# A change to a kernel

A Trainium2 kernel in Tile. Each change is traced through the code before it is run; then its result is given, and at the end why.

## The reference

~~~python
import jax, jax.numpy as jnp
from jax import lax
import numpy as np
D_MODEL = 1024
BATCH = 1
SEQ = 1024
DEPTH = 1
GLA_HEADS = 4
GLA_DK = 64
GLA_DV = 128
GLA_RANK = 16
GLA_TAU = 16.0
GLA_CHUNK = 64
SGU_GROUPS = 4
SGU_DC = 128
SGU_CHUNK = 128
D_FF = 4 * D_MODEL
EPS = 1e-6
GLA_QK = GLA_HEADS * GLA_DK
GLA_V = GLA_HEADS * GLA_DV
SGU_W = SGU_GROUPS * SGU_DC
D_MIX = GLA_V + SGU_W
IN_SIZES = (GLA_QK, GLA_QK, GLA_V, GLA_V, GLA_RANK, GLA_RANK, SGU_W, SGU_W)
D_IN = GLA_QK * 2 + GLA_V * 2 + GLA_RANK * 2 + SGU_W * 2
SPLIT_POINTS = (GLA_QK, 2 * GLA_QK, 2 * GLA_QK + GLA_V, 2 * GLA_QK + 2 * GLA_V,
                2 * GLA_QK + 2 * GLA_V + GLA_RANK, 2 * GLA_QK + 2 * GLA_V + 2 * GLA_RANK,
                2 * GLA_QK + 2 * GLA_V + 2 * GLA_RANK + SGU_W)
kernel_name = "hybrid_gla_sgu_encoder"
def rmsnorm(x, g):
    xf = x.astype(jnp.float32)
    y = xf * lax.rsqrt(jnp.mean(xf * xf, axis=-1, keepdims=True) + EPS)
    return (y * g.astype(jnp.float32)).astype(x.dtype)
def gla_one_direction(q, k, v, log_a, strict):
    B, S, H, K = q.shape
    V = v.shape[-1]
    C = GLA_CHUNK
    N = S // C
    q = q.reshape(B, N, C, H, K)
    k = k.reshape(B, N, C, H, K)
    v = v.reshape(B, N, C, H, V)
    b = jnp.cumsum(log_a.reshape(B, N, C, H, K), axis=2)
    b_mid = b[:, :, C // 2:C // 2 + 1]
    q_in = q * jnp.exp(b - b_mid)
    k_in = k * jnp.exp(b_mid - b)
    scores = jnp.einsum('bnchk,bnjhk->bnhcj', q_in, k_in)
    idx = jnp.arange(C)
    mask = (idx[:, None] > idx[None, :]) if strict else (idx[:, None] >= idx[None, :])
    scores = jnp.where(mask, scores, 0.0)
    o_intra = jnp.einsum('bnhcj,bnjhv->bnchv', scores, v)
    b_last = b[:, :, -1]
    kv = jnp.einsum('bnchk,bnchv->bnhkv', k * jnp.exp(b_last[:, :, None] - b), v)
    def step(state, inp):
        dec, kv_n = inp
        return dec[..., None] * state + kv_n, state
    init = jnp.zeros((B, H, K, V), q.dtype)
    _, s_in = lax.scan(step, init, (jnp.moveaxis(jnp.exp(b_last), 1, 0), jnp.moveaxis(kv, 1, 0)))
    s_in = jnp.moveaxis(s_in, 0, 1)
    o_inter = jnp.einsum('bnchk,bnhkv->bnchv', q * jnp.exp(b), s_in)
    return (o_intra + o_inter).reshape(B, S, H, V)
def gla_mixer(q, k, v, g, a_f, a_b, w_a2_f, b_a_f, w_a2_b, b_a_b, norm_g):
    B, S, _ = q.shape
    f32 = jnp.float32
    q = q.astype(f32).reshape(B, S, GLA_HEADS, GLA_DK) * (GLA_DK ** -0.5)
    k = k.astype(f32).reshape(B, S, GLA_HEADS, GLA_DK)
    v = v.astype(f32).reshape(B, S, GLA_HEADS, GLA_DV)
    log_a_f = (jax.nn.log_sigmoid(a_f.astype(f32) @ w_a2_f.astype(f32) + b_a_f.astype(f32)) / GLA_TAU
               ).reshape(B, S, GLA_HEADS, GLA_DK)
    log_a_b = (jax.nn.log_sigmoid(a_b.astype(f32) @ w_a2_b.astype(f32) + b_a_b.astype(f32)) / GLA_TAU
               ).reshape(B, S, GLA_HEADS, GLA_DK)
    o_f = gla_one_direction(q, k, v, log_a_f, False)
    flip = lambda t: jnp.flip(t, axis=1)
    o_b = flip(gla_one_direction(flip(q), flip(k), flip(v), flip(log_a_b), True))
    o = o_f + o_b
    o = o * lax.rsqrt(jnp.mean(o * o, axis=-1, keepdims=True) + EPS) * norm_g.astype(f32)
    return o.reshape(B, S, GLA_V) * jax.nn.silu(g.astype(f32))
def sgu_mixer(u, v, norm_g, w_s, b_s):
    B, S, _ = u.shape
    f32 = jnp.float32
    N = S // SGU_CHUNK
    v = v.astype(f32).reshape(B, N, SGU_CHUNK, SGU_GROUPS, SGU_DC)
    v = v * lax.rsqrt(jnp.mean(v * v, axis=-1, keepdims=True) + EPS) * norm_g.astype(f32)
    mixed = jnp.einsum('gpq,bnqgc->bnpgc', w_s.astype(f32), v) + b_s.astype(f32).T[:, :, None]
    return u.astype(f32) * mixed.reshape(B, S, SGU_W)
def setup_inputs(seed: int = 0) -> dict:
    key = jax.random.key(seed)
    ks = jax.random.split(key, 20)
    nrm = lambda k, shape, s: jax.random.normal(k, shape, jnp.float32) * s
    L = DEPTH
    return {
        "x": nrm(ks[0], (BATCH, SEQ, D_MODEL), 1.0),
        "norm_mix_g": 1.0 + nrm(ks[1], (L, D_MODEL), 0.02),
        "w_in": nrm(ks[2], (L, D_MODEL, D_IN), D_MODEL ** -0.5),
        "w_a2_fwd": nrm(ks[3], (L, GLA_RANK, GLA_QK), GLA_RANK ** -0.5),
        "b_a_fwd": 1.5 + nrm(ks[4], (L, GLA_QK), 1.0),
        "w_a2_bwd": nrm(ks[5], (L, GLA_RANK, GLA_QK), GLA_RANK ** -0.5),
        "b_a_bwd": 1.5 + nrm(ks[6], (L, GLA_QK), 1.0),
        "gla_norm_g": 1.0 + nrm(ks[7], (L, GLA_HEADS, GLA_DV), 0.02),
        "sgu_norm_g": 1.0 + nrm(ks[8], (L, SGU_GROUPS, SGU_DC), 0.02),
        "w_s": nrm(ks[9], (L, SGU_GROUPS, SGU_CHUNK, SGU_CHUNK), SGU_CHUNK ** -0.5),
        "b_s": 1.0 + nrm(ks[10], (L, SGU_GROUPS, SGU_CHUNK), 0.1),
        "w_out": nrm(ks[11], (L, D_MIX, D_MODEL), D_MIX ** -0.5),
        "norm_mlp_g": 1.0 + nrm(ks[12], (L, D_MODEL), 0.02),
        "w_mlp1": nrm(ks[13], (L, D_MODEL, D_FF), D_MODEL ** -0.5),
        "w_mlp2": nrm(ks[14], (L, D_FF, D_MODEL), D_FF ** -0.5),
        "final_norm_g": 1.0 + nrm(ks[15], (D_MODEL,), 0.02),
    }
def reference(x, norm_mix_g, w_in, w_a2_fwd, b_a_fwd, w_a2_bwd, b_a_bwd, gla_norm_g,
              sgu_norm_g, w_s, b_s, w_out, norm_mlp_g, w_mlp1, w_mlp2, final_norm_g):
    for l in range(DEPTH):
        h = rmsnorm(x, norm_mix_g[l])
        z = h @ w_in[l]
        q, k, v, g, a_f, a_b, su, sv = jnp.split(z, SPLIT_POINTS, axis=-1)
        o_gla = gla_mixer(q, k, v, g, a_f, a_b, w_a2_fwd[l], b_a_fwd[l],
                          w_a2_bwd[l], b_a_bwd[l], gla_norm_g[l]).astype(x.dtype)
        o_sgu = sgu_mixer(jax.nn.gelu(su, approximate=False), jax.nn.gelu(sv, approximate=False),
                          sgu_norm_g[l], w_s[l], b_s[l]).astype(x.dtype)
        x = x + jnp.concatenate([o_gla, o_sgu], axis=-1) @ w_out[l]
        h = rmsnorm(x, norm_mlp_g[l])
        x = x + jnp.square(jax.nn.relu(h @ w_mlp1[l])) @ w_mlp2[l]
    return rmsnorm(x, final_norm_g)
_first_inputs = setup_inputs
def setup_inputs(seed=0):
    import zlib
    import numpy as np
    out = dict(_first_inputs(seed))
    spreads = {}
    factors = {}
    for name, (base, spread) in spreads.items():
        noise = np.random.default_rng([zlib.crc32(name.encode()), seed]).standard_normal(out[name].shape)
        drawn = base * np.exp(spread * noise) if base else spread * noise
        out[name] = __import__('jax').numpy.asarray(drawn.astype(out[name].dtype))
    for name, factor in factors.items():
        out[name] = (out[name] * factor).astype(out[name].dtype)
    return out
_narrow_inputs = setup_inputs
def setup_inputs(seed=0):
    out = dict(_narrow_inputs(seed))
    wider = {'gla_norm_g': 8.98, 'sgu_norm_g': 8.66, 'norm_mlp_g': 4.05, 'final_norm_g': 3.2}
    for name, times in wider.items():
        mean = out[name].mean()
        out[name] = (mean + times * (out[name] - mean)).astype(out[name].dtype)
    return out
_drawn_inputs = setup_inputs
def setup_inputs(seed=0):
    import zlib
    import numpy as np
    out = dict(_drawn_inputs(seed))
    spreads = {}
    factors = {}
    for name, (base, spread) in spreads.items():
        noise = np.random.default_rng([zlib.crc32(name.encode()), seed]).standard_normal(out[name].shape)
        drawn = base * np.exp(spread * noise) if base else spread * noise
        out[name] = __import__('jax').numpy.asarray(drawn.astype(out[name].dtype))
    for name, factor in factors.items():
        out[name] = (out[name] * factor).astype(out[name].dtype)
    return out
~~~

## The kernel

This version passes the check below. Parts that the changes do not touch are left out, as marked.

~~~python
from contextlib import ExitStack
import concourse.bass as bass
import concourse.tile as tile
from concourse import mybir
from concourse._compat import with_exitstack
F32 = mybir.dt.float32
F32R = mybir.dt.float32r
U8 = mybir.dt.uint8
BF16 = mybir.dt.bfloat16
AF = mybir.ActivationFunctionType
ALU = mybir.AluOpType
AX = mybir.AxisListType
P = 128
S = 1024
D = 1024
NT = S // P
KT = D // P
H = 4
EPS = 1e-6
FF = 4096
NFF = FF // P
HP = 400
G1, G2, GG, GS = 0, 8, 16, 20
# ... lines 24 to 49 left out
):
    nc = tc.nc
    tiny = ctx.enter_context(tc.tile_pool(name="sm", bufs=1))
    pool = ctx.enter_context(tc.tile_pool(name="sb", bufs=1))
    psum = ctx.enter_context(tc.tile_pool(name="ps", bufs=1, space=bass.MemoryType.PSUM))
    cnt = [0]
    def sb(tag, bufs, shape=(P, 512), dt=F32):
        cnt[0] += 1
        home = tiny if tag in ("sm", "rso", "r3") else pool
        return home.tile(list(shape), dt, tag=tag, bufs=bufs, name=f"{tag}{cnt[0]}")
    def one(name, shape, dt=F32):
        return tiny.tile(list(shape), dt, tag=name, bufs=1, name=name)
    def bank(tag, bufs=4):
        cnt[0] += 1
        return psum.tile([P, 512], F32, tag=tag, bufs=bufs, name=f"{tag}{cnt[0]}")
    table = {"last": None, "logexp": False}
    def in_table_order(ins):
        if table["last"] is not None:
            tc.add_manual_dep(
                ins.ins,
                table["last"].ins.name,
                mybir.DependencyInfo(mybir.DependencyClass.NoSync, mybir.DependencyReason.DATA),
                reason="table order",
            )
        table["last"] = ins
    def act(out, in_, func, **kw):
        logexp = func in (AF.Exp, AF.Ln)
        if logexp and not table["logexp"]:
            in_table_order(nc.scalar.preload_act_table_set("natural_log_exp_and_others"))
        table["logexp"] = logexp
        in_table_order(nc.scalar.activation(out=out, in_=in_, func=func, **kw))
    def pf():
        return bank("pf")
    def pg():
        return bank("pg")
    def mm(o, lhsT, rhs, start, stop, more=False):
        tc.keep_in_program_order(
            nc.tensor.matmul(out=o, lhsT=lhsT, rhs=rhs, start=start, stop=stop, skip_group_check=more)
        )
    def transp(o, i):
        tc.keep_in_program_order(nc.tensor.transpose(out=o, in_=i, identity=cid))
    def v3(ap, a):
        return ap.rearrange("p (a b) -> p a b", a=a)
    def bcast_in(ap, n):
        return ap[:, None, :].broadcast_to([ap.shape[0], n, ap.shape[1]])
    def bcast_out(ap, n):
        return ap[:, :, None].broadcast_to([ap.shape[0], ap.shape[1], n])
    def split(src, hi, lo, scale=None):
        if scale is None:
            nc.scalar.copy(out=hi, in_=src)
            return nc.vector.tensor_tensor(out=lo, in0=src, in1=hi.bitcast(F32), op=ALU.subtract)
        else:
            nc.scalar.activation(out=hi, in_=src, func=AF.Copy, scale=scale)
            nc.vector.scalar_tensor_tensor(
                out=lo, in0=src, scalar=scale, in1=hi.bitcast(F32), op0=ALU.mult, op1=ALU.subtract
            )
    def wpiece(src):
        with tc.high_priority(offset=HP):
            raw = sb("wr", 2)
            nc.sync.dma_start(out=raw, in_=src)
            hi, lo = sb("wh", 3, dt=F32R), sb("wl", 3, dt=F32R)
            split(raw, hi, lo)
        return hi, lo
    cid, cuf, cub = one("ident", [P, P]), one("cuf", [P, P]), one("cub", [P, P])
    ccols = one("cols", [P, 24])
    one("pad", [P, 8])
    warm = sb("tmp", 2)
    nc.gpsimd.memset(warm, 0.0)
    nc.scalar.copy(out=one("wact", [P, 8]), in_=warm[:, 0:8])
    wps = pg()
    for i in range(2):
        mm(wps, warm[:, :P], warm, True, True)
    mm(wps[:, :P], warm[:, :P], warm[:, :P], True, True)
    nc.sync.dma_start(out=ccols, in_=cols)
    xh = {}
    xl = {}
    wvp = []
    for k in range(KT):
        for hf in range(2):
            raw = sb("qk", 8)
            a, b = sb("xa", 16, dt=F32R), sb("xb", 16, dt=F32R)
            g = ccols[:, G1 + k : G1 + k + 1]
            xh[k, hf], xl[k, hf] = a, b
            if k == 0 and hf == 0:
                wraw = sb("wr", 2)
                whi, wlo = sb("wh", 3, dt=F32R), sb("wl", 3, dt=F32R)
                h0, h1 = slice(0, 256), slice(256, 512)
                nc.sync.dma_start(out=raw[:, h0], in_=xT[0, :, h0])
                nc.sync.dma_start(out=wraw, in_=wv[0])
                nc.sync.dma_start(out=raw[:, h1], in_=xT[0, :, h1])
                nc.vector.tensor_copy(out=whi, in_=wraw)
                split(raw[:, h0], a[:, h0], b[:, h0], g)
                nc.vector.tensor_tensor(out=wlo, in0=wraw, in1=whi.bitcast(F32), op=ALU.subtract)
                split(raw[:, h1], a[:, h1], b[:, h1], g)
                wvp.append((whi, wlo))
            else:
                nc.sync.dma_start(out=raw, in_=xT[k, :, hf * 512 : hf * 512 + 512])
                split(raw, a, b, g)
                if hf == 0:
                    wvp.append(wpiece(wv[k]))
    nc.sync.dma_start(out=cid, in_=ident)
    nc.sync.dma_start(out=cuf, in_=cumf)
    nc.sync.dma_start(out=cub, in_=cumb)
    mkf = one("mkf", [P, P], U8)
    nc.vector.tensor_scalar(out=mkf, in0=cuf, scalar1=16.0, scalar2=None, op0=ALU.mult)
    mkb = one("mkb", [P, P], U8)
    nc.vector.scalar_tensor_tensor(out=mkb, in0=cub, scalar=16.0, in1=cid, op0=ALU.mult, op1=ALU.subtract)
    mhalf = one("mhalf", [P, 32])
    nc.gpsimd.memset(mhalf, -0.5)
    def rsqrt_mean(dst, ss, n, count):
        nc.gpsimd.tensor_scalar(out=dst, in0=ss, scalar1=1.0 / count, scalar2=EPS, op0=ALU.mult, op1=ALU.add)
        nc.gpsimd.tensor_tensor(out=dst, in0=dst, in1=mhalf[:, :n], op=ALU.pow)
    def kouter(pieces, ts, banks, k, last):
        hi, lo = pieces
        for i, t in enumerate(ts):
            c = slice((t % 4) * P, (t % 4) * P + P)
            a, b = xh[k, t // 4][:, c], xl[k, t // 4][:, c]
            mm(banks[i], a, hi, k == 0, False)
            mm(banks[i], a, lo, False, False)
            mm(banks[i], b, hi, False, k == last)
    vb = [pf() if t % 2 == 0 else pg() for t in range(NT)]
    for k in range(KT):
        kouter(wvp[k], range(NT), vb, k, KT - 1)
    ss = one("ss", [P, 16])
    for t in range(NT):
        for hf in range(2):
            raw = sb("qk", 8)
            nc.sync.dma_start(out=raw, in_=xn[t, :, hf * 512 : hf * 512 + 512])
            nc.scalar.activation(out=raw, in_=raw, func=AF.Square, accum_out=ss[:, hf * 8 + t : hf * 8 + t + 1])
    rs1 = one("rs1", [P, 8])
    nc.vector.tensor_tensor(out=rs1, in0=ss[:, 0:8], in1=ss[:, 8:16], op=ALU.add)
    rsqrt_mean(rs1, rs1, 8, D)
    rs2 = one("rs2", [P, 8])
    nc.vector.tensor_tensor(out=rs2, in0=rs1, in1=rs1, op=ALU.mult)
    V = sb("V", 2, [P, 8, 4, P])
    for t in range(NT):
        src = v3(vb[t], 4)
        sc = rs2[:, t : t + 1]
        if t % 2 == 0:
            nc.scalar.activation(out=V[:, t], in_=src, func=AF.Copy, scale=sc)
        else:
            nc.vector.tensor_scalar(out=V[:, t], in0=src, scalar1=sc, scalar2=None, op0=ALU.mult)
    R = sb("R", 1, [P, S])
    for hf in range(2):
        rb = pg()
        for i in range(4):
            t = hf * 4 + i
            mm(rb[:, i * P : i * P + P], rs1[:, t : t + 1].broadcast_to([P, P]), cid, True, True)
        nc.scalar.copy(out=R[:, hf * 512 : hf * 512 + 512], in_=rb)
    w2s = sb("k", 6, dt=F32R)
    A = [sb("k", 6, dt=F32R) for hf in range(2)]
    cba = sb("k", 6)
    nc.sync.dma_start(out=cba, in_=ba.broadcast_to([P, 512]))
    raw = sb("wr", 2)
    nc.sync.dma_start(out=raw, in_=wa2)
    nc.scalar.copy(out=w2s, in_=raw)
    nc.vector.tensor_tensor(out=w2s[64:96], in0=raw[64:96], in1=w2s[64:96].bitcast(F32), op=ALU.subtract)
    wac = []
    raw = sb("wr", 2)
# ... lines 209 to 219 left out
        for hf in range(2):
            mm(ab[hf], w, xh[k, hf], k == 0, False)
            mm(ab[hf], w, xl[k, hf], False, k == KT - 1)
    for hf in range(2):
        tmp = sb("sg", 2)
        nc.vector.tensor_tensor(out=tmp, in0=ab[hf], in1=R[:, hf * 512 : hf * 512 + 512], op=ALU.mult)
        nc.scalar.copy(out=A[hf], in_=tmp)
        nc.vector.tensor_tensor(out=A[hf][32:64], in0=tmp[32:64], in1=A[hf][32:64].bitcast(F32), op=ALU.subtract)
    def proj(src, done):
        banks = [pf(), pf()]
        for p in range(2):
            hi, lo = wpiece(src[p])
            for hf in range(2):
                for kk in range(4):
                    k = p * 4 + kk
                    a, b = hi[:, kk * P : kk * P + P], lo[:, kk * P : kk * P + P]
                    mm(banks[hf], a, xh[k, hf], k == 0, False)
                    mm(banks[hf], a, xl[k, hf], False, False)
                    mm(banks[hf], b, xh[k, hf], False, k == KT - 1)
                if p == 1:
                    done(banks[hf], hf)
                yield
    q2, k2 = {}, {}
    def qk_evac(dst, i):
        def done(ps, hf):
            r = R[:, hf * 512 : hf * 512 + 512]
            for j in range(2):
                t = sb("qk", 8)
                own = slice(64 * j, 64 * j + 64)
                oth = slice(64 - 64 * j, 128 - 64 * j)
                with tc.high_priority(offset=HP):
                    if dst is k2:
                        nc.scalar.copy(out=t[own], in_=ps[own])
                    else:
                        nc.vector.tensor_tensor(out=t[own], in0=ps[own], in1=r[own], op=ALU.mult)
                nc.scalar.copy(out=t[oth], in_=t[own])
                dst[2 * i + j, hf] = t
        return done
    la = {}
    def gate(h, hf):
        pt = pg()
        for i in range(4):
# ... lines 262 to 266 left out
        m = sb("tmp", 2)
# ... lines 268 to 273 left out
    lo64, hi64 = slice(0, 64), slice(64, 128)
    X, qd, Pm, dec = {}, {}, {}, {}
    qin, kin, kd, on = {}, {}, {}, {}
    def st_cum(h, hf):
        l = la[h, hf]
        pb = pg()
        for i in range(4):
            c = slice(i * P, i * P + P)
            mm(pb[0:64, c], l[:, i * P : i * P + 64], cuf, True, True)
            mm(pb[64:128, c], l[:, i * P + 64 : i * P + P], cub, True, True)
        b3 = v3(pb, 8)
        sm = sb("sm", 4, [P, 3, 8])
        nc.vector.tensor_copy(out=sm[lo64, 0], in_=b3[lo64, :, 32])
        nc.vector.tensor_copy(out=sm[hi64, 0], in_=b3[hi64, :, 31])
        nc.vector.tensor_copy(out=sm[lo64, 2], in_=b3[lo64, :, 63])
        nc.vector.tensor_copy(out=sm[hi64, 2], in_=b3[hi64, :, 0])
        ki, qi = sb("kin", 2), sb("qin", 2)
        nc.vector.tensor_tensor(out=v3(ki, 8), in0=b3, in1=bcast_out(sm[:, 0], 64), op=ALU.subtract)
        nc.vector.tensor_tensor(out=sm[:, 1], in0=sm[:, 2], in1=sm[:, 0], op=ALU.subtract)
        act(out=qi, in_=ki, func=AF.Exp)
        act(out=ki, in_=ki, func=AF.Exp, scale=-1.0)
        act(out=sm, in_=sm, func=AF.Exp)
        dec[h, hf] = sm
        nc.vector.scalar_tensor_tensor(
            out=qi, in0=qi, scalar=0.125, in1=q2[h, hf], op0=ALU.mult, op1=ALU.mult
        )
        nc.vector.tensor_tensor(out=ki, in0=ki, in1=k2[h, hf], op=ALU.mult)
        qin[h, hf], kin[h, hf] = qi, ki
        d = sb("kd", 1)
        nc.vector.tensor_tensor(out=v3(d, 8), in0=v3(ki, 8), in1=bcast_out(sm[:, 1], 64), op=ALU.mult)
        kd[h, hf] = d
        qq = sb("qd", 4)
        nc.vector.tensor_tensor(out=v3(qq, 8), in0=v3(qi, 8), in1=bcast_out(sm[:, 0], 64), op=ALU.mult)
        qd[h, hf] = qq
    def st_score(h, hf):
        pm = sb("P", 4)
        nc.gpsimd.memset(pm, 0.0)
        p3 = v3(pm, 4)
        for rows, mk in ((lo64, mkf), (hi64, mkb)):
            sc = pg()
            for i in range(4):
                for j, r in ((0, lo64), (1, hi64)):
                    c = slice(i * P + j * 64, i * P + j * 64 + 64)
                    mm(sc[r, i * 64 : i * 64 + 64], kin[h, hf][rows, c], qin[h, hf][rows, c], True, True)
            for r in (lo64, hi64):
                nc.vector.copy_predicated(p3[r, :, r], bcast_in(mk[r, r], 4), sc[r, 0:256].rearrange("p (a b) -> p a b", a=4))
        Pm[h, hf] = pm
    kn = {}
    def st_tr(h, hf):
        kt = pg()
        for i in range(4):
            c = slice(i * P, i * P + P)
            transp(kt[:, c], kd[h, hf][:, c])
        kn[h, hf] = sb("kn", 2)
        nc.scalar.copy(out=kn[h, hf], in_=kt)
    def st_kv(h, hf):
        if hf == 0:
            X[h] = sb("X", 2, [P, 16, P])
            nc.gpsimd.memset(X[h][0:64, 0, :], 0.0)
            nc.gpsimd.memset(X[h][64:128, 15, :], 0.0)
        x = X[h]
        sm = dec[h, hf]
        kv = [pg(), pg()]
        for i in range(4):
            c = slice(i * P, i * P + P)
            for j, r in ((0, lo64), (1, hi64)):
                mm(kv[j][:, c], kn[h, hf][r, c], V[r, hf * 4 + i, h, :], True, True)
        n0 = hf * 8
        for j in range(2):
            src = v3(kv[j], 4)[hi64]
            if n0 + j == 0:
                nc.scalar.copy(out=x[hi64, 1:6:2, :], in_=src[:, 1:4])
            else:
                nc.scalar.copy(out=x[hi64, n0 + j - 1 : n0 + j + 6 : 2, :], in_=src)
        for i in range(8):
            n = n0 + i
            if n < 15:
                nc.vector.scalar_tensor_tensor(
                    out=x[lo64, n + 1, :], in0=x[lo64, n, :], scalar=sm[lo64, 2, i : i + 1],
                    in1=v3(kv[i % 2], 4)[lo64, i // 2], op0=ALU.mult, op1=ALU.add,
                )
        if hf == 1:
            for n in range(14, 0, -1):
                nc.vector.scalar_tensor_tensor(
                    out=x[hi64, n - 1, :], in0=x[hi64, n, :], scalar=dec[h, n // 8][hi64, 2, n % 8 : n % 8 + 1],
                    in1=x[hi64, n - 1, :], op0=ALU.mult, op1=ALU.add,
                )
    def st_attend(h, hf):
        po = pg()
        for i in range(4):
            c = slice(i * P, i * P + P)
            t = hf * 4 + i
            mm(po[:, c], Pm[h, hf][:, c], V[:, t, h, :], True, False)
            for j in range(2):
                r = slice(j * 64, j * 64 + 64)
                mm(po[r, c], qd[h, hf][:, i * P + j * 64 : i * P + j * 64 + 64], X[h][:, 2 * t + j, :], False, True)
        o = sb("tmp", 2)
        rs = sb("rso", 2, [P, 8])
        for i in range(4):
            c = slice(i * P, i * P + P)
            nc.scalar.activation(out=o[:, c], in_=po[:, c], func=AF.Square, accum_out=rs[:, i : i + 1])
        rsqrt_mean(rs[:, 4:8], rs[:, 0:4], 4, P)
        nc.vector.tensor_tensor(out=v3(o, 4), in0=v3(po, 4), in1=bcast_out(rs[:, 4:8], P), op=ALU.mult)
        on[h, hf] = o
    def st_out(h, hf):
        ot = pg()
        for i in range(4):
            c = slice(i * P, i * P + P)
            transp(ot[:, c], on[h, hf][:, c])
        nc.scalar.activation(
            out=V[:, hf * 4 : hf * 4 + 4, h, :], in_=v3(ot, 4), func=AF.Copy, scale=ccols[:, GG + h : GG + h + 1]
        )
    cws = sb("k", 6)
    nc.sync.dma_start(out=cws, in_=wsT)
    cbs = sb("k", 6)
    nc.sync.dma_start(out=cbs, in_=bs.broadcast_to([P, 512]))
    SV = sb("V", 2, [P, 8, 4, P])
    rsv = one("rsv", [P, 2, 32])
    def sgu_v(hf):
        banks = [pf() for _ in range(4)]
        for k in range(KT):
            kouter(wpiece(wsv[k]), range(hf * 4, hf * 4 + 4), banks, k, KT - 1)
            if k < KT - 1:
                yield
        for i in range(4):
            t = hf * 4 + i
            act(out=SV[:, t], in_=v3(banks[i], 4), func=AF.Gelu, scale=rs1[:, t : t + 1])
        for i in range(4):
            t = hf * 4 + i
            junk = sb("sg", 2)
            nc.scalar.activation(out=v3(junk, 4), in_=SV[:, t], func=AF.Square)
            nc.vector.tensor_reduce(out=rsv[:, 0, t * 4 : t * 4 + 4], in_=v3(junk, 4), op=ALU.add, axis=AX.X)
        n = slice(hf * 16, hf * 16 + 16)
        rsqrt_mean(rsv[:, 1, n], rsv[:, 0, n], 16, P)
        for i in range(4):
            t = hf * 4 + i
            for g in range(4):
                n = t * 4 + g
                nc.scalar.activation(out=SV[:, t, g, :], in_=SV[:, t, g, :], func=AF.Copy, scale=rsv[:, 1, n : n + 1])
        yield
    def sgu_mix(hf, g):
        mx = pg()
        for i in range(4):
            mm(mx[:, i * P : i * P + P], SV[:, hf * 4 + i, g, :], cws[:, g * P : g * P + P], True, True)
        nc.vector.scalar_tensor_tensor(
            out=SV[:, hf * 4 : hf * 4 + 4, g, :], in0=v3(mx, 4), scalar=ccols[:, GS + g : GS + g + 1],
            in1=bcast_in(cbs[:, g * P : g * P + P], 4), op0=ALU.mult, op1=ALU.add,
        )
    def gated(dst, j, func):
        def done(ps, hf):
            t = sb("sg", 2)
            nc.vector.tensor_tensor(out=t, in0=ps, in1=R[:, hf * 512 : hf * 512 + 512], op=ALU.mult)
            act(out=t, in_=t, func=func)
            d = dst[:, hf * 4 : hf * 4 + 4, j, :]
            nc.vector.tensor_tensor(out=d, in0=d, in1=v3(t, 4), op=ALU.mult)
        return done
    def stream():
        yield from proj(wq[0], qk_evac(q2, 0))
        yield from proj(wk[0], qk_evac(k2, 0))
        yield from sgu_v(0)
        yield from proj(wq[1], qk_evac(q2, 1))
        yield from sgu_v(1)
        yield from proj(wk[1], qk_evac(k2, 1))
        yield from proj(wg[0], gated(V, 0, AF.Silu))
        for g in range(4):
            yield from proj(wsu[g], gated(SV, g, AF.Gelu))
        for h in range(1, H):
            yield from proj(wg[h], gated(V, h, AF.Silu))
    ev = []
    for h in range(H):
        for hf in range(2):
            u = 2 * h + hf
            b0 = 7 + 6 * u
            for off, fn in ((-3, gate), (0, st_cum), (3, st_score), (4, st_tr), (5, st_kv)):
                ev.append((b0 + off, fn, h, hf))
            b1 = 7 + 6 * (2 * h + 1) + 10
            ev.append((b1 + hf, st_attend, h, hf))
            ev.append((b1 + 3 + hf, st_out, h, hf))
    for g in range(4):
        ev.append((21 + g, lambda hf, g: sgu_mix(hf, g), 0, g))
        ev.append((33 + g, lambda hf, g: sgu_mix(hf, g), 1, g))
    ev.sort(key=lambda e: e[0])
    pos = 0
    for _ in stream():
        pos += 1
        while ev and ev[0][0] <= pos:
            _, fn, h, hf = ev.pop(0)
            fn(h, hf)
    for _, fn, h, hf in ev:
        fn(h, hf)
    mh, ml = {}, {}
    for src, base in ((SV, 4), (V, 0)):
        for j in range(4):
            for hf in range(2):
                a, b = sb("xa", 16, dt=F32R), sb("xb", 16, dt=F32R)
                split(src[:, hf * 4 : hf * 4 + 4, j, :], v3(a, 4), v3(b, 4))
                mh[base + j, hf], ml[base + j, hf] = a, b
    less = [("la", 3)] * 3 + [("qk", 8)] * 8 + [("qin", 2)] * 2 + [("kin", 2)] * 2
    less += [("P", 4)] * 4 + [("qd", 4)] * 4 + [("kd", 1)]
    homes = less + ["X"] * 8 + ["V"] * 16 + [("xb", 16)] * 8
    big = {"X": [], "V": []}
    def xc_tile():
        home = homes.pop(0)
        if isinstance(home, tuple):
            return sb(*home, dt=F32R)
        n = {"X": 4, "V": 8}[home]
        if not big[home]:
            t = sb(home, 2, [P, n, 512], F32R)
            big[home] = [t[:, i] for i in range(n)]
        return big[home].pop(0)
    def sub(out, a, b, eng=None):
        (eng or nc.vector).tensor_tensor(out=out, in0=a, in1=b, op=ALU.subtract)
    def add(out, a, b, eng=None):
        (eng or nc.vector).tensor_tensor(out=out, in0=a, in1=b, op=ALU.add)
    dram = ctx.enter_context(tc.tile_pool(name="dr", bufs=1, space=bass.MemoryType.DRAM))
    x2n = dram.tile([NT, P, D], F32, name="x2n", tag="x2n", bufs=1)
    x2t = {}
    def x2_natural(d):
        for hf in range(2):
            tp = pg()
            for i in range(4):
                c = slice(i * P, i * P + P)
                transp(tp[:, c], x2t[d, hf][:, c])
            st = sb("tmp", 2)
            nc.scalar.copy(out=st, in_=tp)
            nc.sync.dma_start(
                out=x2n[hf * 4 : hf * 4 + 4, :, d * P : d * P + P].rearrange("t p c -> p t c"), in_=v3(st, 4)
            )
    XC = {n: {} for n in ("B11", "B21", "T2", "T1", "T3", "B22", "T4")}
    def x2_combine(j):
        B = {}
        for d, r in ((j, "B1"), (4 + j, "B2")):
            for hf in range(2):
                b = sb("k", 6)
                nc.scalar.activation(out=b, in_=x2t[d, hf], func=AF.Copy, scale=ccols[:, G2 + d : G2 + d + 1])
                B[r + "12"[hf]] = b
        def put(n, src):
            a, b = xc_tile(), xc_tile()
            split(src, a, b)
            XC[n][j] = (a, b)
        put("B11", B["B11"])
        put("B21", B["B21"])
        T1 = sb("k", 6)
        sub(T1, B["B12"], B["B11"])
        T2 = sb("k", 6)
        sub(T2, B["B22"], T1)
        put("T2", T2)
        put("T1", T1)
        T3 = B["B12"]
        sub(T3, B["B22"], B["B12"])
        put("T3", T3)
        put("B22", B["B22"])
        sub(T2, B["B21"], T2)
        put("T4", T2)
    order = [0, 4, 1, 5, 2, 6, 3, 7]
    for n, d in enumerate(order):
        banks = [pf(), pf()]
        for p, k0 in ((1, 4), (0, 0)):
            hi, lo = wpiece(wo[d, p])
            for hf in range(2):
                for kk in range(4):
                    k = k0 + kk
                    a, b = hi[:, kk * P : kk * P + P], lo[:, kk * P : kk * P + P]
                    mm(banks[hf], a, mh[k, hf], k == 4, False)
                    mm(banks[hf], a, ml[k, hf], False, False)
                    mm(banks[hf], b, mh[k, hf], False, k == 3)
        for hf in range(2):
            with tc.high_priority(offset=HP):
                t = sb(("sg", "kn")[n % 2], 2)
                nc.sync.dma_start(out=t, in_=xT[d, :, hf * 512 : hf * 512 + 512])
            nc.vector.tensor_tensor(out=t, in0=banks[hf], in1=t, op=ALU.add)
            x2t[d, hf] = t
        if n % 2 == 1:
            x2_combine(d - 4)
        if n > 0:
            x2_natural(order[n - 1])
    def in_order(ins, after):
        if after is not None:
            tc.add_manual_dep(
                ins.ins,
                after.ins.name,
                mybir.DependencyInfo(mybir.DependencyClass.NoSync, mybir.DependencyReason.DATA),
                reason="order of use",
            )
        return ins
    NPAIR = NFF // 2
    ROLES = ("A11", "A12", "A22", "S1", "S2", "S3", "S4")
    hid = {(r, p): dram.tile([P, 512], F32, name=f"h{r}_{p}", tag=f"h{r}_{p}", bufs=1) for r in ROLES for p in range(NPAIR)}
    def winograd_w1(p):
        A, out = {}, {}
        with tc.high_priority(offset=HP):
            for n, f, kh in (("A11", 0, 0), ("A12", 0, 1), ("A21", 1, 0), ("A22", 1, 1)):
                if p > 0:
                    A[n] = sb("k", 6)
                elif f == 0:
                    A[n] = sb("wr", 2)
                else:
                    if kh == 0:
                        pair0 = sb("R", 1, [P, D])
                    A[n] = pair0[:, kh * 512 : kh * 512 + 512]
                nc.sync.dma_start(out=A[n], in_=w1[2 * p + f, kh])
            def put(n):
                a, b = sb("xa", 16, dt=F32R), sb("xa", 16, dt=F32R)
                split(A[n], a, b)
                out[n] = (a, b)
            put("A11")
            put("A12")
            for i, n in enumerate(("S1", "S2", "S3", "S4")):
                A[n] = sb(("wh", "wl")[i % 2], 3) if p == 0 else sb("xb", 16)
            add(A["S1"], A["A21"], A["A22"])
            sub(A["S2"], A["S1"], A["A11"])
# ... lines 585 to 591 left out
        return out
    def product1(bank, A, B, first):
        hi, lo = A
        for kk in range(4):
            a, b = hi[:, kk * P : kk * P + P], lo[:, kk * P : kk * P + P]
            xh, xl = B[kk]
            mm(bank, a, xh, first and kk == 0, False, not first)
            mm(bank, a, xl, False, False, not first)
            mm(bank, b, xh, False, kk == 3, not first)
    def relu2(dst, src):
        nc.vector.scalar_tensor_tensor(out=dst, in0=src, scalar=0.0, in1=src, op0=ALU.max, op1=ALU.mult)
    def keep(role, p, src):
        nc.sync.dma_start(out=hid[role, p], in_=src)
    def mlp1(p):
        W = winograd_w1(p)
# ... lines 607 to 609 left out
        nc.scalar.copy(out=p1, in_=b)
        product1(a, W["A12"], XC["B21"], True)
        h11 = sb("sg", 2)
# ... lines 613 to 617 left out
        nc.scalar.copy(out=u2, in_=b)
        product1(c, W["S1"], XC["T1"], True)
        p5 = sb("wh", 3)
        nc.scalar.copy(out=p5, in_=c)
        product1(b, W["S3"], XC["T3"], False)
        u3 = sb("wl", 3)
        nc.scalar.copy(out=u3, in_=b)
# ... lines 625 to 629 left out
        s1 = sb("tmp", 2)
# ... lines 631 to 641 left out
        last = nc.scalar.copy(out=h12, in_=b)
# ... lines 643 to 648 left out
    r2 = one("r2", [P, 8])
    def row_square(t, after):
        r = sb("R", 1, [P, D])
        nc.sync.dma_start(out=r, in_=x2n[t])
        in_order(nc.scalar.activation(out=r, in_=r, func=AF.Square, accum_out=r2[:, t : t + 1]), after)
# ... lines 654 to 656 left out
        last = mlp1(p)
# ... lines 658 to 666 left out
    def load2(t, src):
        sn[0] = in_order(nc.sync.dma_start(out=t, in_=src), sn[0])
        return t
    def h_load(role, p):
        with tc.high_priority(offset=HP2):
            streams.append(streams.pop(0))
            return load2(sb(*streams[-1]), hid[role, p])
    def w2_load(f, dh, t=None):
        with tc.high_priority(offset=HP2):
            if t is None:
                raws.append(raws.pop(0))
                t = sb(*raws[-1])
            return load2(t, w2[f, :, dh * 512 : dh * 512 + 512])
    def put2(src):
        with tc.high_priority(offset=HP2):
            a, b = sb("xa", 16, dt=F32R), sb("xa", 16, dt=F32R)
            loq.append(split(src, a, b))
        return a, b
    def sub2(out, a, b):
        with tc.high_priority(offset=HP2):
            in_order(nc.vector.tensor_tensor(out=out, in0=a, in1=b, op=ALU.subtract), loq[-8])
    def product2(banks, A, B, first, last):
        hh, hl = A
        wh, wl = B
        for tt in range(4):
            c = slice(tt * P, tt * P + P)
            mm(banks[tt], hh[:, c], wh, first, False)
            mm(banks[tt], hh[:, c], wl, False, False)
            mm(banks[tt], hl[:, c], wh, False, last)
    B11, B22, T2 = {}, {}, {}
    X, Y = [pf() for _ in range(4)], [pg() for _ in range(4)]
    raws = [("k", 6)] * 6
    with tc.high_priority(offset=HP2):
        pair0 = sb("R", 1, [P, D])
# ... lines 701 to 707 left out
                big.append(sb("V", 2, [P, 8, 512]))
# ... lines 709 to 716 left out
    U = [sb(*ctags.pop()) for _ in range(4)]
    C11 = [sb(*ctags.pop()) for _ in range(4)]
    u5 = [sb(*ctags.pop()) for _ in range(4)]
    HPE = 400
    with tc.high_priority(offset=HPE):
# ... lines 722 to 725 left out
    X, Y = [pf() for _ in range(4)], [pg() for _ in range(4)]
# ... lines 727 to 729 left out
        with tc.high_priority(offset=HP2):
            if p % 4 == 0 and p >= 8:
                xbig = sb("X", 2, [P, 4, 512])
# ... lines 733 to 744 left out
    with tc.high_priority(offset=HPE):
# ... lines 746 to 751 left out
    rows, rows0 = {}, []
    def row_load(t):
        if t == 0:
            rows0.append(sb("V", 2, [P, 8, 512]))
        for dh in range(2):
            rows[t, dh] = sb("qk", 8) if t >= 4 else rows0[0][:, 2 * t + dh]
            load2(rows[t, dh], x2n[t, :, dh * 512 : dh * 512 + 512])
    def row_add(t, dh, src, sl=slice(0, 512)):
        dst = rows[t, dh][:, sl]
        nc.vector.scalar_tensor_tensor(
            out=dst, in0=src[:, sl], scalar=r2[:, t : t + 1], in1=dst, op0=ALU.mult, op1=ALU.add
        )
    def sq(r, i, src, n):
        junk = sb("tmp", 2)
        nc.scalar.activation(out=junk[:, :n], in_=src, func=AF.Square, scale=D**-0.5, accum_out=r[:, i : i + 1])
        if i == 0:
            nc.gpsimd.tensor_scalar(out=r[:, 4:5], in0=r[:, 0:1], scalar1=EPS, scalar2=None, op0=ALU.add)
        else:
            nc.gpsimd.tensor_tensor(out=r[:, 4:5], in0=r[:, 4:5], in1=r[:, i : i + 1], op=ALU.add)
    X, Y = [pf() for _ in range(4)], [pg() for _ in range(4)]
# ... lines 772 to 774 left out
    for p in range(NPAIR):
# ... lines 776 to 785 left out
        if p == 2:
            gB = sb("R", 1, [P, D])
            load2(gB, gfin.broadcast_to([P, D]))
        if 2 <= p < 6:
            t = 2 + p
            row_load(t)
            row_add(t, 0, U[t - 4])
            row_add(t, 1, u5[t - 4])
        if 9 <= p < 13:
            t = p - 9
            row_load(t)
            row_add(t, 0, C11[t])
            sq(r0[t], 0, rows[t, 0], 512)
            row_add(t, 1, u5[t])
            nc.vector.tensor_tensor(out=rows[t, 0], in0=rows[t, 0], in1=gB[:, 0:512], op=ALU.mult)
    def finish(t, r):
        nc.gpsimd.tensor_tensor(out=r[:, 5:6], in0=r[:, 4:5], in1=mhalf[:, :1], op=ALU.pow)
        s = r[:, 5:6]
        left, right = rows[t, 0], rows[t, 1]
        if t < 4:
            tc.keep_in_program_order(nc.scalar.activation(out=left, in_=left, func=AF.Copy, scale=s))
        else:
            nc.vector.scalar_tensor_tensor(
                out=left, in0=left, scalar=s, in1=gB[:, 0:512], op0=ALU.mult, op1=ALU.mult
            )
        tc.keep_in_program_order(
            nc.vector.scalar_tensor_tensor(
                out=right, in0=right, scalar=s, in1=gB[:, 512:D], op0=ALU.mult, op1=ALU.mult
            )
        )
        nc.scalar.dma_start(out=out[t, :, 0:512], in_=left)
        nc.sync.dma_start(out=out[t, :, 512:D], in_=right)
    with tc.high_priority(offset=HPE):
        for tt in range(4):
            row_add(4 + tt, 0, Y[tt])
    for tt in range(4):
        t = 4 + tt
        row_add(t, 0, X[tt])
        row_add(t, 1, X[tt])
        r = sb("r3", 8, [P, 8])
        sq(r, 0, rows[t, 0], 512)
        sq(r, 1, rows[t, 1], 512)
        finish(t, r)
    X = [pg() for _ in range(4)]
    TAILP = 3
    tail = []
    for p in range(NPAIR):
        s4, b22 = put2(h_load("S4", p)), put2(B22[p])
        if p < NPAIR - TAILP:
            product2(X, s4, b22, p == 0, False)
        else:
            tail.append((s4, b22))
    for tt in range(4):
        c = slice(tt * P, tt * P + P)
        for i, ((hh, hl), (wh, wl)) in enumerate(tail):
            mm(X[tt], hh[:, c], wh, False, False)
            mm(X[tt], hh[:, c], wl, False, False)
            mm(X[tt], hl[:, c], wh, False, i == TAILP - 1)
        pieces = [(0, 512)] if tt < 3 else [(0, 256), (256, 256)]
        for i, (c0, n) in enumerate(pieces):
            row_add(tt, 1, X[tt], slice(c0, c0 + n))
            sq(r0[tt], i + 1, rows[tt, 1][:, c0 : c0 + n], n)
        finish(tt, r0[tt])
def _constants():
    import numpy as np
    j, i = np.arange(P)[:, None], np.arange(P)[None, :]
    same = (j // 64) == (i // 64)
    return {
        "ident": np.eye(P, dtype=np.float32),
        "cumf": ((same & (j <= i)) / 16.0).astype(np.float32),
        "cumb": ((same & (j >= i)) / 16.0).astype(np.float32),
    }
def _layout(inp):
# ... lines 859 to 863 left out
    wq, wk, wv, wg, waf, wab, wsu, wsv = np.split(w_in, [256, 512, 1024, 1536, 1552, 1568, 2080], axis=1)
    def by_channel(w):
        K, C = w.shape
        t = w.reshape(K // 512, 4, P, C // P, P)
        return t.transpose(3, 0, 2, 1, 4).reshape(C // P, K // 512, P, 512)
    cols = np.zeros((P, 24), f32)
# ... lines 870 to 901 left out
def kernel(**inputs):
# ... lines 903 to 907 left out
    args = [
        nc.dram_tensor(name, a.shape, mybir.dt.from_np(a.dtype), kind="ExternalInput").ap()
        for name, a in arrays.items()
    ]
    args.append(nc.dram_tensor("out", (NT, P, D), F32, kind="ExternalOutput").ap())
# ... lines 913 to 917 left out
~~~

## The check

Each version is built for the chip and then run in the instruction-level simulator with its race detector on. The run must end, and the outputs must be finite and agree with the reference within bounds. A version can fail by a data race, a semaphore race, a deadlock, NaN or inf, wrong values, a read of memory that it has not written, or a refusal by the build. The simulator fills memory that was never written with NaN and refuses most reads of bytes that still belong to an earlier tile. Tile gives a tile its slot at its first write; tiles of one tag take their slots in the order in which the code first writes them, while other ready work may be reordered; a deadlock over slots is found when the kernel is built. The race detector takes semaphore waits and drains, with what follows from them, as order. Queue order serves between TensorE's matmuls and transposes, except in the row-tile case below; on another engine it does not order a compute instruction's write after an earlier compute instruction's read, whatever the distance. It also counts as data races, when nothing orders them, two engines on one PSUM bank and 32-partition quadrant, reads included; two matmuls from different row tiles of one tiling mode into one bank and quadrant; and two Pool instructions in which different Q7 cores both read or both write the same 16 partitions, the cores being counted from each operand's start partition. A wait on an engine's compute instruction covers its earlier compute instructions. Most reads of SBUF or PSUM bytes last written under another tensor's name are refused, padding included.

## Change 1, to the kernel above

~~~diff
--- before.py
+++ after.py
@@ -115,15 +115,21 @@
     one("pad", [P, 8])
     warm = sb("tmp", 2)
     nc.gpsimd.memset(warm, 0.0)
-    nc.scalar.copy(out=one("wact", [P, 8]), in_=warm[:, 0:8])
     wps = pg()
-    for i in range(2):
-        mm(wps, warm[:, :P], warm, True, True)
-    mm(wps[:, :P], warm[:, :P], warm[:, :P], True, True)
-    nc.sync.dma_start(out=ccols, in_=cols)
+    for n in (512, 256, 128):
+        mm(wps[:, :n], warm[:, :P], warm[:, :n], True, True)
     xh = {}
     xl = {}
     wvp = []
+    def in_order(ins, after):
+        if after is not None:
+            tc.add_manual_dep(
+                ins.ins,
+                after.ins.name,
+                mybir.DependencyInfo(mybir.DependencyClass.NoSync, mybir.DependencyReason.DATA),
+                reason="order of use",
+            )
+        return ins
     for k in range(KT):
         for hf in range(2):
             raw = sb("qk", 8)
@@ -134,11 +140,21 @@
                 wraw = sb("wr", 2)
                 whi, wlo = sb("wh", 3, dt=F32R), sb("wl", 3, dt=F32R)
                 h0, h1 = slice(0, 256), slice(256, 512)
-                nc.sync.dma_start(out=raw[:, h0], in_=xT[0, :, h0])
-                nc.sync.dma_start(out=wraw, in_=wv[0])
-                nc.sync.dma_start(out=raw[:, h1], in_=xT[0, :, h1])
+                with tc.high_priority(offset=1000):
+                    first = nc.scalar.dma_start(out=raw[:, h0], in_=xT[0, :, h0])
+                    table["last"] = in_order(
+                        nc.scalar.preload_act_table_set("natural_log_exp_and_others"), first
+                    )
+                    table["logexp"] = True
+                    in_table_order(nc.scalar.copy(out=one("wact", [P, 8]), in_=warm[:, 0:8]))
+                    lead = nc.sync.dma_start(out=wraw, in_=wv[0])
+                    lead = in_order(nc.sync.dma_start(out=ccols, in_=cols), lead)
+                    lead = in_order(nc.sync.dma_start(out=raw[:, h1], in_=xT[0, :, h1]), lead)
                 nc.vector.tensor_copy(out=whi, in_=wraw)
-                split(raw[:, h0], a[:, h0], b[:, h0], g)
+                in_table_order(nc.scalar.activation(out=a[:, h0], in_=raw[:, h0], func=AF.Copy, scale=g))
+                nc.vector.scalar_tensor_tensor(
+                    out=b[:, h0], in0=raw[:, h0], scalar=g, in1=a[:, h0].bitcast(F32), op0=ALU.mult, op1=ALU.subtract
+                )
                 nc.vector.tensor_tensor(out=wlo, in0=wraw, in1=whi.bitcast(F32), op=ALU.subtract)
                 split(raw[:, h1], a[:, h1], b[:, h1], g)
                 wvp.append((whi, wlo))
@@ -165,6 +181,13 @@
             c = slice((t % 4) * P, (t % 4) * P + P)
             a, b = xh[k, t // 4][:, c], xl[k, t // 4][:, c]
             mm(banks[i], a, hi, k == 0, False)
+            if k == 0 and len(ts) == NT:
+                mm(banks[i], b, hi, False, False)
+                if i % 2 == 1:
+                    for j in (i - 1, i):
+                        cj = slice((j % 4) * P, (j % 4) * P + P)
+                        mm(banks[j], xh[k, j // 4][:, cj], lo, False, False)
+                continue
             mm(banks[i], a, lo, False, False)
             mm(banks[i], b, hi, False, k == last)
     vb = [pf() if t % 2 == 0 else pg() for t in range(NT)]
@@ -300,21 +323,22 @@
         nc.vector.tensor_tensor(out=ki, in0=ki, in1=k2[h, hf], op=ALU.mult)
         qin[h, hf], kin[h, hf] = qi, ki
         d = sb("kd", 1)
-        nc.vector.tensor_tensor(out=v3(d, 8), in0=v3(ki, 8), in1=bcast_out(sm[:, 1], 64), op=ALU.mult)
+        nc.gpsimd.tensor_tensor(out=v3(d, 8), in0=v3(ki, 8), in1=bcast_out(sm[:, 1], 64), op=ALU.mult)
         kd[h, hf] = d
         qq = sb("qd", 4)
-        nc.vector.tensor_tensor(out=v3(qq, 8), in0=v3(qi, 8), in1=bcast_out(sm[:, 0], 64), op=ALU.mult)
+        nc.gpsimd.tensor_tensor(out=v3(qq, 8), in0=v3(qi, 8), in1=bcast_out(sm[:, 0], 64), op=ALU.mult)
         qd[h, hf] = qq
     def st_score(h, hf):
         pm = sb("P", 4)
         nc.gpsimd.memset(pm, 0.0)
         p3 = v3(pm, 4)
-        for rows, mk in ((lo64, mkf), (hi64, mkb)):
-            sc = pg()
-            for i in range(4):
+        both = [pg(), pg()]
+        for i in range(4):
+            for rows, sc in ((lo64, both[0]), (hi64, both[1])):
                 for j, r in ((0, lo64), (1, hi64)):
                     c = slice(i * P + j * 64, i * P + j * 64 + 64)
                     mm(sc[r, i * 64 : i * 64 + 64], kin[h, hf][rows, c], qin[h, hf][rows, c], True, True)
+        for mk, sc in ((mkf, both[0]), (mkb, both[1])):
             for r in (lo64, hi64):
                 nc.vector.copy_predicated(p3[r, :, r], bcast_in(mk[r, r], 4), sc[r, 0:256].rearrange("p (a b) -> p a b", a=4))
         Pm[h, hf] = pm
@@ -363,10 +387,13 @@
         for i in range(4):
             c = slice(i * P, i * P + P)
             t = hf * 4 + i
-            mm(po[:, c], Pm[h, hf][:, c], V[:, t, h, :], True, False)
+            mm(po[:, c], Pm[h, hf][:, c], V[:, t, h, :], i == 0, True, i > 0)
+        for i in range(4):
+            c = slice(i * P, i * P + P)
+            t = hf * 4 + i
             for j in range(2):
                 r = slice(j * 64, j * 64 + 64)
-                mm(po[r, c], qd[h, hf][:, i * P + j * 64 : i * P + j * 64 + 64], X[h][:, 2 * t + j, :], False, True)
+                mm(po[r, c], qd[h, hf][:, i * P + j * 64 : i * P + j * 64 + 64], X[h][:, 2 * t + j, :], False, True, True)
         o = sb("tmp", 2)
         rs = sb("rso", 2, [P, 8])
         for i in range(4):
@@ -380,8 +407,9 @@
         for i in range(4):
             c = slice(i * P, i * P + P)
             transp(ot[:, c], on[h, hf][:, c])
-        nc.scalar.activation(
-            out=V[:, hf * 4 : hf * 4 + 4, h, :], in_=v3(ot, 4), func=AF.Copy, scale=ccols[:, GG + h : GG + h + 1]
+        nc.vector.scalar_tensor_tensor(
+            out=V[:, hf * 4 : hf * 4 + 4, h, :], in0=v3(ot, 4), scalar=ccols[:, GG + h : GG + h + 1],
+            in1=v3(gates[h, hf], 4), op0=ALU.mult, op1=ALU.mult,
         )
     cws = sb("k", 6)
     nc.sync.dma_start(out=cws, in_=wsT)
@@ -391,8 +419,16 @@
     rsv = one("rsv", [P, 2, 32])
     def sgu_v(hf):
         banks = [pf() for _ in range(4)]
-        for k in range(KT):
-            kouter(wpiece(wsv[k]), range(hf * 4, hf * 4 + 4), banks, k, KT - 1)
+        ts = list(range(hf * 4, hf * 4 + 4))
+        first = [wpiece(wsv[k]) for k in range(2)]
+        for k in range(2):
+            kouter(first[k], ts[:3], banks, k, KT - 1)
+        yield
+        for k in range(2):
+            kouter(first[k], ts[3:], banks[3:], k, KT - 1)
+        yield
+        for k in range(2, KT):
+            kouter(wpiece(wsv[k]), ts, banks, k, KT - 1)
             if k < KT - 1:
                 yield
         for i in range(4):
@@ -407,9 +443,10 @@
         rsqrt_mean(rsv[:, 1, n], rsv[:, 0, n], 16, P)
         for i in range(4):
             t = hf * 4 + i
-            for g in range(4):
-                n = t * 4 + g
-                nc.scalar.activation(out=SV[:, t, g, :], in_=SV[:, t, g, :], func=AF.Copy, scale=rsv[:, 1, n : n + 1])
+            eng = nc.gpsimd
+            eng.tensor_tensor(
+                out=SV[:, t], in0=SV[:, t], in1=bcast_out(rsv[:, 1, t * 4 : t * 4 + 4], P), op=ALU.mult
+            )
         yield
     def sgu_mix(hf, g):
         mx = pg()
@@ -419,39 +456,49 @@
             out=SV[:, hf * 4 : hf * 4 + 4, g, :], in0=v3(mx, 4), scalar=ccols[:, GS + g : GS + g + 1],
             in1=bcast_in(cbs[:, g * P : g * P + P], 4), op0=ALU.mult, op1=ALU.add,
         )
+    gates = {}
+    def gate_v(h):
+        def done(ps, hf):
+            t = gates[h, hf] = sb("sg", 2)
+            nc.vector.tensor_tensor(out=t, in0=ps, in1=R[:, hf * 512 : hf * 512 + 512], op=ALU.mult)
+            act(out=t, in_=t, func=AF.Silu)
+        return done
     def gated(dst, j, func):
         def done(ps, hf):
             t = sb("sg", 2)
             nc.vector.tensor_tensor(out=t, in0=ps, in1=R[:, hf * 512 : hf * 512 + 512], op=ALU.mult)
             act(out=t, in_=t, func=func)
             d = dst[:, hf * 4 : hf * 4 + 4, j, :]
-            nc.vector.tensor_tensor(out=d, in0=d, in1=v3(t, 4), op=ALU.mult)
+            nc.gpsimd.tensor_tensor(out=d, in0=d, in1=v3(t, 4), op=ALU.mult)
         return done
     def stream():
         yield from proj(wq[0], qk_evac(q2, 0))
         yield from proj(wk[0], qk_evac(k2, 0))
         yield from sgu_v(0)
         yield from proj(wq[1], qk_evac(q2, 1))
+        yield from proj(wk[1], qk_evac(k2, 1))
+        yield from proj(wg[0], gate_v(0))
         yield from sgu_v(1)
-        yield from proj(wk[1], qk_evac(k2, 1))
-        yield from proj(wg[0], gated(V, 0, AF.Silu))
-        for g in range(4):
-            yield from proj(wsu[g], gated(SV, g, AF.Gelu))
-        for h in range(1, H):
-            yield from proj(wg[h], gated(V, h, AF.Silu))
+        yield from proj(wg[1], gate_v(1))
+        yield from proj(wsu[0], gated(SV, 0, AF.Gelu))
+        yield from proj(wsu[1], gated(SV, 1, AF.Gelu))
+        yield from proj(wg[2], gate_v(2))
+        yield from proj(wsu[2], gated(SV, 2, AF.Gelu))
+        yield from proj(wsu[3], gated(SV, 3, AF.Gelu))
+        yield from proj(wg[3], gate_v(3))
     ev = []
     for h in range(H):
         for hf in range(2):
             u = 2 * h + hf
             b0 = 7 + 6 * u
-            for off, fn in ((-3, gate), (0, st_cum), (3, st_score), (4, st_tr), (5, st_kv)):
+            for off, fn in ((-3 if u == 2 else -4, gate), (0, st_cum), (4, st_score), (5, st_tr), (7, st_kv)):
                 ev.append((b0 + off, fn, h, hf))
-            b1 = 7 + 6 * (2 * h + 1) + 10
+            b1 = 7 + 6 * (2 * h + 1) + 11
             ev.append((b1 + hf, st_attend, h, hf))
-            ev.append((b1 + 3 + hf, st_out, h, hf))
+            ev.append((b1 + 4 + hf, st_out, h, hf))
     for g in range(4):
         ev.append((21 + g, lambda hf, g: sgu_mix(hf, g), 0, g))
-        ev.append((33 + g, lambda hf, g: sgu_mix(hf, g), 1, g))
+        ev.append((41 + g, lambda hf, g: sgu_mix(hf, g), 1, g))
     ev.sort(key=lambda e: e[0])
     pos = 0
     for _ in stream():
@@ -547,15 +594,6 @@
             x2_combine(d - 4)
         if n > 0:
             x2_natural(order[n - 1])
-    def in_order(ins, after):
-        if after is not None:
-            tc.add_manual_dep(
-                ins.ins,
-                after.ins.name,
-                mybir.DependencyInfo(mybir.DependencyClass.NoSync, mybir.DependencyReason.DATA),
-                reason="order of use",
-            )
-        return ins
     NPAIR = NFF // 2
     ROLES = ("A11", "A12", "A22", "S1", "S2", "S3", "S4")
     hid = {(r, p): dram.tile([P, 512], F32, name=f"h{r}_{p}", tag=f"h{r}_{p}", bufs=1) for r in ROLES for p in range(NPAIR)}
@@ -799,10 +837,14 @@
             row_add(t, 1, u5[t])
             nc.vector.tensor_tensor(out=rows[t, 0], in0=rows[t, 0], in1=gB[:, 0:512], op=ALU.mult)
     def finish(t, r):
+        if t == 3:
+            return finish_last(t, r)
         nc.gpsimd.tensor_tensor(out=r[:, 5:6], in0=r[:, 4:5], in1=mhalf[:, :1], op=ALU.pow)
         s = r[:, 5:6]
         left, right = rows[t, 0], rows[t, 1]
-        if t < 4:
+        if t == 2:
+            held.append(s)
+        elif t < 4:
             tc.keep_in_program_order(nc.scalar.activation(out=left, in_=left, func=AF.Copy, scale=s))
         else:
             nc.vector.scalar_tensor_tensor(
@@ -813,8 +855,31 @@
                 out=right, in0=right, scalar=s, in1=gB[:, 512:D], op0=ALU.mult, op1=ALU.mult
             )
         )
+        if t != 2:
+            nc.scalar.dma_start(out=out[t, :, 0:512], in_=left)
+        nc.sync.dma_start(out=out[t, :, 512:D], in_=right)
+    held = []
+    def finish_last(t, r):
+        left, right = rows[t, 0], rows[t, 1]
+        rg = sb("tmp", 2)
+        tc.keep_in_program_order(
+            nc.vector.tensor_tensor(out=rg, in0=right, in1=gB[:, 512:D], op=ALU.mult)
+        )
+        before = rows[t - 1, 0]
+        tc.keep_in_program_order(nc.scalar.activation(out=before, in_=before, func=AF.Copy, scale=held[0]))
+        nc.sync.dma_start(out=out[t - 1, :, 0:512], in_=before)
+        nc.gpsimd.tensor_tensor(out=r[:, 5:6], in0=r[:, 4:5], in1=mhalf[:, :1], op=ALU.pow)
+        s = r[:, 5:6]
+        a, b = slice(0, 256), slice(256, 512)
+        tc.keep_in_program_order(
+            nc.vector.tensor_scalar(out=rg, in0=rg, scalar1=s, scalar2=None, op0=ALU.mult)
+        )
+        tc.keep_in_program_order(nc.scalar.activation(out=left[:, a], in_=left[:, a], func=AF.Copy, scale=s))
+        tc.keep_in_program_order(
+            nc.vector.tensor_scalar(out=left[:, b], in0=left[:, b], scalar1=s, scalar2=None, op0=ALU.mult)
+        )
+        nc.sync.dma_start(out=out[t, :, 512:D], in_=rg)
         nc.scalar.dma_start(out=out[t, :, 0:512], in_=left)
-        nc.sync.dma_start(out=out[t, :, 512:D], in_=right)
     with tc.high_priority(offset=HPE):
         for tt in range(4):
             row_add(4 + tt, 0, Y[tt])
~~~

### Trace

**Step 1. Hunks.**
- Warm-up: matmuls of 512, 256 and 128 columns into `wps`; `wact` and `ccols` move; `in_order` moves up.
- First tile: `raw[:, h0]` loads on the ACT queue; the activation table is preloaded early, with `logexp` True.
- `kouter`: new term order at k=0 with eight banks.
- `st_cum`: `d` and `qq` move to Pool.
- `st_score`: two `pg` banks interleaved.
- `st_attend`: one start per bank.
- `st_out`: multiplies by `gates`, which are tag `sg`, 2 slots.
- `sgu_v`: three banks first, then the fourth; the scale moves to Pool.
- `stream` and `ev`: new order and offsets.
- `finish`: t=2's left half is held; t=3 goes to `finish_last`.

**Step 2. Start.** Is any tile read before it is written? `raw[:, h0]` and `raw[:, h1]` are disjoint halves, each loaded before its split in code. `ccols` is loaded inside the block, before `activation(... scale=g)`. `warm` is memset before both the matmuls and the `wact` copy. `in_order` takes objects with `.ins`, as its existing DMA use in `load2` does. The chain DMA, preload, copy, activation points forward only. `logexp` True skips one later preload, which affects table placement only; the Trainium skill says the compiler back end puts a load before every activation that needs one.

**Step 3. `kouter`, k=0.** For i=0: a·hi with start, then b·hi. For i=1 the same, then a·lo into banks 0 and 1. i=7 ends with banks 6 and 7. Every bank gets all three terms with its start first. `sgu_v` passes lists of 3, 1 or 4, so `len(ts) == NT` is false there. `banks[3:]` with `ts[3:]` pairs bank 3 with token tile `ts[3]`. `first` holds two of three `wh` slots; k=2 takes the third, and k=3 needs a release from matmuls already earlier in code.

**Step 4. Positions.** `proj` yields 4, calling `done` before its third and fourth yields. `sgu_v` yields 2+5+1=8. So: wq0 1–4, wk0 5–8, sgu_v(0) 9–16, wq1 17–20, wk1 21–24, wg0 25–28, sgu_v(1) 29–36, wg1 37–40, wsu0 41–44, wsu1 45–48, wg2 49–52, wsu2 53–56, wsu3 57–60, wg3 61–64.
Attend for h is at 24+12h and 25+12h, out at 28+12h and 29+12h.

**Step 5. `gates` in two `sg` slots.** Is a gate defined before `st_out`, and free before a third `sg` write? h=0: made at 27 and 28, read at 28 and 29, next `sg` at 36 (junk). h=1: 39, 40; read 40, 41; next 43. h=2: 51, 52; read 52, 53; next 55. h=3: 63, 64; read 64 and in the loop after the stream. All closed by position. The operands are one PSUM input `ot`, an SBUF pointer scalar and SBUF `gates`, legal on VectorE. Both factors are channel by token, [P,4,P]. V's last reader, `st_attend`, precedes.

**Step 6. `qk`, 8 slots.** wq0 and wk0 fill eight. wq1's four tiles (19, 20) take those freed by st_cum(0,0) at 7 and st_cum(0,1) at 13. wk1's hf 0 pair (23) takes those freed by st_cum(1,0) at 19. The hf 1 pair (24) needs q2[1,1] and k2[1,1], freed by st_cum(1,1) at 25, which is later in code. Deadlock? The blocked copies hold one `pf` bank. wg0's two banks come from wq1's, already evacuated, so the segment up to 25 runs on PE. st_cum(1,1) needs `la` (gate at 21), kin (freed at 23), kd (freed at 24), and qd's fourth slot. Its Exp chain holds only `act` calls, and the `k2` copies are plain `nc.scalar.copy`. Nothing in st_cum(1,1) waits for k2[2,1] or k2[3,1]; other ready work may pass, so this is a delay only.

**Step 7. `tmp`, 2 slots.** `on[0,0]` and `on[0,1]` (24, 25) hold both until 28 and 29, and gate(2,0) is now at 27 with `m = sb("tmp", 2)`. Does `m` wait in a cycle? Its slot is freed by st_out(0,0)'s transposes. In PE order these follow gate's `pt` matmuls and wg0's last segment, neither needing `m`. Their bank: at most kv's two and `pt` precede, leaving one of four `pg`. The DVE multiply needs gates[0,0], whose Silu was issued before gate(2,0)'s activations in the table chain. Only gates[0,1]'s Silu follows the blocked gate, and the transposes do not need it. If unseen lines of `gate` take a second `tmp`, it waits for the transposes at 29, after sgu_v(1)'s first three banks. Two `pf` are free from wk1, and wg0's are released by plain multiplies into free `sg` slots. No cycle there either. At 39 the pattern repeats against out at 40 with gates[1,0] at 39; u=7's gate at 45 lies clear of attend at 48.

**Step 8. Other tags and data order.** kd: written b0, read b0+5, next b0+6. kn: 12, 18, 24 against kv 14, 20, 26. P: fifth at 35, after attend 24, 25. qd: fifth at 31. sm: fifth at 31, after kv at 20. X[2] at 38 follows attend at 25. Attend(1) at 36 follows kv(1,1) at 32. h=2 st_cum at 31 follows wk1. sgu_mix(1,g) at 41–44 precedes gated(SV,0) hf 1 at 44 and all later ones.

**Step 9. PSUM in score and attend.** Score sends row tile 0–63 only to `both[0]` and 64–127 only to `both[1]`, so no two row tiles share a bank. Columns 0–255 on both halves are written before the predicated copies. In attend, i=0's start clears the whole bank's bits in all quadrants, as the Trainium skill's PSUM page states for `first_mm`. i=1–3 then overwrite clear columns and set bits, and the `qd` matmuls add. `skip_group_check` covers each later write.

**Step 10. Pool operands.** `d`, `qq`, SV scaling and `gated` use SBUF only, 128 partitions from 0, so cores keep their own 16. Broadcast shapes are [P,8,64] and [P,4,128]. `rsv` values are finished before the scale by dependency tracking.

**Step 11. Tail.** t=0 and 1 are unchanged. t=2 stores its right half and holds r0[2][:, 5:6]. t=3: `rg` = right·gB after both `row_add` pieces; rows[2,0], already multiplied by gB in the p loop, is scaled by `held[0]` and stored. The pow follows three sums in column 4. `rg`, left a (ACT) and left b (DVE) are scaled, and both halves stored. All eight row halves for t=0–3 reach `out` once. `rg` takes a `tmp` after the two junks, whose only accesses are the activations that write them.

**Step 12. Weighing.** No fault was followed to the end. The riskiest access is the `tmp` write in gate at 27, closed by `transp(ot[:, c], on[h, hf][:, c])` needing nothing from that gate; next is the `qk` wait, closed by st_cum(1,1)'s independence. The residual doubt is the builder's slot scheduling and the unseen part of `gate`. The forecast is a pass.

Verdict before the run: it passes the check (chance of passing: 82 in 100).

### Result

The version passed the check. It also gave the right result on a Trainium2 chip.

## Why change 1 passed

A near version gave wrong values:

~~~text
output 0 (1, 1024, 1024): relative error 2.929e-01 (under 2e-2 is asked for); farthest at (0, 921, 664): 0.3646082580089569 for -1.2403018474578857
~~~

From that version to this one (the hunks that bear on the fault; 11 others are left out):

~~~diff
--- before.py
+++ after.py
@@ -381,6 +408,7 @@
             c = slice(i * P, i * P + P)
             transp(ot[:, c], on[h, hf][:, c])
-        nc.scalar.activation(
-            out=V[:, hf * 4 : hf * 4 + 4, h, :], in_=v3(ot, 4), func=AF.Copy, scale=ccols[:, GG + h : GG + h + 1]
+        nc.vector.scalar_tensor_tensor(
+            out=V[:, hf * 4 : hf * 4 + 4, h, :], in0=v3(ot, 4), scalar=ccols[:, GG + h : GG + h + 1],
+            in1=v3(gates[h, hf], 4), op0=ALU.mult, op1=ALU.mult,
         )
     cws = sb("k", 6)
@@ -420,4 +457,11 @@
             in1=bcast_in(cbs[:, g * P : g * P + P], 4), op0=ALU.mult, op1=ALU.add,
         )
+    gates = {}
+    def gate_v(h):
+        def done(ps, hf):
+            t = gates[h, hf] = sb("sg", 2)
+            nc.vector.tensor_tensor(out=t, in0=ps, in1=R[:, hf * 512 : hf * 512 + 512], op=ALU.mult)
+            act(out=t, in_=t, func=AF.Silu)
+        return done
     def gated(dst, j, func):
         def done(ps, hf):
@@ -426,5 +470,5 @@
             act(out=t, in_=t, func=func)
             d = dst[:, hf * 4 : hf * 4 + 4, j, :]
-            nc.vector.tensor_tensor(out=d, in0=d, in1=v3(t, 4), op=ALU.mult)
+            nc.gpsimd.tensor_tensor(out=d, in0=d, in1=v3(t, 4), op=ALU.mult)
         return done
     def stream():
@@ -433,11 +477,14 @@
         yield from sgu_v(0)
         yield from proj(wq[1], qk_evac(q2, 1))
+        yield from proj(wk[1], qk_evac(k2, 1))
+        yield from proj(wg[0], gate_v(0))
         yield from sgu_v(1)
-        yield from proj(wk[1], qk_evac(k2, 1))
-        yield from proj(wg[0], gated(V, 0, AF.Silu))
-        for g in range(4):
-            yield from proj(wsu[g], gated(SV, g, AF.Gelu))
-        for h in range(1, H):
-            yield from proj(wg[h], gated(V, h, AF.Silu))
+        yield from proj(wg[1], gate_v(1))
+        yield from proj(wsu[0], gated(SV, 0, AF.Gelu))
+        yield from proj(wsu[1], gated(SV, 1, AF.Gelu))
+        yield from proj(wg[2], gate_v(2))
+        yield from proj(wsu[2], gated(SV, 2, AF.Gelu))
+        yield from proj(wsu[3], gated(SV, 3, AF.Gelu))
+        yield from proj(wg[3], gate_v(3))
     ev = []
     for h in range(H):
@@ -445,12 +492,12 @@
             u = 2 * h + hf
             b0 = 7 + 6 * u
-            for off, fn in ((-3, gate), (0, st_cum), (3, st_score), (4, st_tr), (5, st_kv)):
+            for off, fn in ((-3 if u == 2 else -4, gate), (0, st_cum), (4, st_score), (5, st_tr), (7, st_kv)):
                 ev.append((b0 + off, fn, h, hf))
             b1 = 7 + 6 * (2 * h + 1) + 11
             ev.append((b1 + hf, st_attend, h, hf))
-            ev.append((b1 + 3 + hf, st_out, h, hf))
+            ev.append((b1 + 4 + hf, st_out, h, hf))
     for g in range(4):
         ev.append((21 + g, lambda hf, g: sgu_mix(hf, g), 0, g))
-        ev.append((33 + g, lambda hf, g: sgu_mix(hf, g), 1, g))
+        ev.append((41 + g, lambda hf, g: sgu_mix(hf, g), 1, g))
     ev.sort(key=lambda e: e[0])
     pos = 0
~~~

The easiest place to break is the order between head 3's attention output and its gate.

In the near version `gated(V, h, AF.Silu)` multiplies `V` in place through `d = dst[:, hf * 4 : hf * 4 + 4, j, :]`, and `st_out` overwrites the same slice. The gate therefore survives only if `st_out` comes first in code. There, with `+ 11` and `b1 + 3 + hf`, `st_out` for h=3 falls at 63 and 64. `wg[3]` fills positions 61–64, and its `done` runs just before the yields 63 and 64, ahead of that position's events. Both halves are multiplied first and then overwritten ungated. Heads 0–2 are written at 27–28, 39–40 and 51–52, before their gates at 35–36, 55–56 and 59–60. One head without its Silu factor is finite and well ordered, so it likely gives the message's relative error 2.929e-01. The parent's `+ 10` put head 3 at 62 and 63, one position early enough.

This version keeps each gate apart in `gates[h, hf]`, made at 63 and 64, and `st_out` multiplies by `in1=v3(gates[h, hf], 4)` at 64 and after the stream. For `V`, no in-place order between gate and output remains to lose; `gated` still multiplies `SV` in place.

The rule comes from the code: Tile keeps the program's data order, here the wrong one.

The trace in hindsight. Step 5 decided it: gates are made before `st_out` and freed before a third `sg` write, and its positions recount correctly. It did not note that the old in-place form made order decisive, and Step 12 ranked the `tmp` slot above this.

Step 6 is false in "kin (freed at 23)": the slot's previous user is st_cum(0,1), whose score is at 17; 23 belongs to st_cum(1,0). The conclusion stands.

Step 8 is false in "sgu_mix(1,g) at 41–44 precedes gated(SV,0) hf 1 at 44": `sgu_mix(1, 3)` runs after that `done`. It is harmless, since group 0 is mixed at 41.

Step 7 partly rested on left-out `gate` lines. The pass settles the slot doubts of Steps 6 and 7 for the build, and the chip run was right too.

To carry over. When event offsets move in a kernel whose stages overwrite and multiply one buffer in place, recount for the last head whether the overwrite still comes before the multiply, remembering that `done` runs before the events of the same position.
